# A change to a kernel

A Trainium2 kernel in Tile for eight cores. Each change is traced through the code before it is run; then its result is given, and at the end why.

## The inputs

From the reference program:

~~~python
D_MODEL = 1024
BATCH = 1
SEQ = 128
DEPTH = 1
DEC_BATCH = 1
DEC_SEQ = 1024
PAST_LEN = 256
GRID_W = 64
CONV_CH = D_MODEL
CONV_W = 31
CONV_PAD = CONV_W // 2
RET_HEADS = 4
RET_DK = 256
RET_DV = 512
RET_QK_W = RET_HEADS * RET_DK
RET_V_W = RET_HEADS * RET_DV
CHUNK = 128
MLP_W = 4 * D_MODEL
PROJ_W = 2 * CONV_CH + 2 * RET_QK_W + 2 * RET_V_W + 2 * D_MODEL
ROPE_BASE = 10000.0
EPS = 1e-6
kernel_name = "hybrid_conformer_retention_dit_step"
_drawn_inputs = setup_float32
def setup_float32(seed: int = 0) -> dict:
    key = jax.random.key(0)
    ks = jax.random.split(key, 24)
    f32 = jnp.float32
    def nrm(k, shape, scale):
        return jax.random.normal(k, shape, f32) * scale
    base_logit = jnp.log(2.0 ** (5.0 + jnp.arange(RET_HEADS, dtype=f32)) - 1.0)
    return {
        "x_prompt": nrm(ks[0], (BATCH, SEQ, D_MODEL), 1.0),
        "x_sample": nrm(ks[1], (DEC_BATCH, DEC_SEQ, D_MODEL), 1.0),
        "c": nrm(ks[2], (DEC_BATCH, D_MODEL), 1.0),
        "state_ret": nrm(ks[3], (DEC_BATCH, DEPTH, 2, RET_HEADS, RET_DK, RET_DV), 0.05),
        "c_ctx": nrm(ks[4], (D_MODEL,), 1.0),
        "norm1_g": 1.0 + nrm(ks[5], (DEPTH, D_MODEL), 0.02),
        "norm2_g": 1.0 + nrm(ks[6], (DEPTH, D_MODEL), 0.02),
        "w_mod": nrm(ks[7], (DEPTH, D_MODEL, 6 * D_MODEL), D_MODEL ** -0.5),
        "b_mod": nrm(ks[8], (DEPTH, 6 * D_MODEL), 0.02),
        "w_in": nrm(ks[9], (DEPTH, D_MODEL, PROJ_W), D_MODEL ** -0.5),
        "conv_dw": nrm(ks[10], (DEPTH, CONV_W, CONV_CH), CONV_W ** -0.5),
        "conv_b": nrm(ks[11], (DEPTH, CONV_CH), 0.02),
        "conv_norm_g": 1.0 + nrm(ks[12], (DEPTH, CONV_CH), 0.02),
        "w_conv_out": nrm(ks[13], (DEPTH, CONV_CH, D_MODEL), CONV_CH ** -0.5),
        "ret_decay_logit": base_logit[None, None, :] + nrm(ks[14], (DEPTH, 2, RET_HEADS), 0.1),
        "w_ret_out": nrm(ks[15], (DEPTH, RET_V_W, D_MODEL), RET_V_W ** -0.5),
        "w_out": nrm(ks[16], (DEPTH, D_MODEL, D_MODEL), D_MODEL ** -0.5),
        "w_mlp1": nrm(ks[17], (DEPTH, D_MODEL, MLP_W), D_MODEL ** -0.5),
        "w_mlp2": nrm(ks[18], (DEPTH, MLP_W, D_MODEL), MLP_W ** -0.5),
        "final_norm_g": 1.0 + nrm(ks[19], (D_MODEL,), 0.02),
    }
def setup_float32(seed=0):
    import zlib
    import numpy as np
    out = dict(_drawn_inputs(seed))
    spreads = {}
    factors = {'state_ret': 200.0,
     'norm1_g': 4.45,
     'norm2_g': 9.152,
     'conv_b': 8.0,
     'conv_norm_g': 69.12,
     'final_norm_g': 19.579}
    for name, (base, spread) in spreads.items():
        noise = np.random.default_rng([zlib.crc32(name.encode()), seed]).standard_normal(out[name].shape)
        drawn = base * np.exp(spread * noise) if base else spread * noise
        out[name] = __import__('jax').numpy.asarray(drawn.astype(out[name].dtype))
    for name, factor in factors.items():
        out[name] = (out[name] * factor).astype(out[name].dtype)
    return out
def setup_inputs():
    return {k: jnp.asarray(v).astype(jnp.bfloat16) for k, v in setup_float32(0).items()}
~~~

## The kernel

This version passes the check below. Parts that the changes do not touch are left out, as marked.

~~~python
import ml_dtypes
import numpy as np
from concourse import mybir, bass
from concourse.libnrt import PhysicalAddress, get_dma_mask_from_physical, logical_to_physical_core_id
G = [list(range(8))]
# ... lines 6 to 34 stand in the diff
        "c": (None, ALLAX),
        "c_ctx": (ALLAX,),
        "w_mod": (None, ALLAX, None),
        "conv_dw": (None, None, ALLAX),
# ... lines 39 to 42 left out
def _tables():
# ... lines 44 to 52 left out
    idx = np.concatenate([
        np.maximum(d, 0), np.maximum(-d, 0), (d >= 0) * 1.0, (d <= 0) * 1.0,
        np.broadcast_to(i + 1, (128, 128)), np.broadcast_to(128 - i, (128, 128)),
# ... lines 56 to 58 left out
    return cs.astype(ml_dtypes.bfloat16), idx.astype(ml_dtypes.bfloat16)
def kernel(tc, ins, outs):
    nc = tc.nc
    bf = mybir.dt.bfloat16
    f32 = mybir.dt.float32
# ... lines 64 to 74 stand in the diff
    cs_d = nc.inline_tensor(cs_np, name="ropetab")
    idx_d = nc.inline_tensor(idx_np, name="idxtab")
    pid = nc.sync.partition_id()
    w_in = ins["w_in"][0].rearrange("(k p) n -> p k n", p=128)
    def act(out, in_, func, **kw):
        return nc.scalar.activation(out, in_, func, **kw)
    from contextlib import ExitStack
    with ExitStack() as es:
# ... lines 83 to 85 left out
        def al(name, shape, dt, s0, s1):
            n = 4 if dt == f32 else 2
            for d in shape[1:]:
                n *= d
            n = (n + 31) // 32 * 32
            off = OFF[name]
            return arena.tile(shape, dt, name=name, offset=off)
        ps = es.enter_context(tc.psum_pool(name="ps", bufs=8))
        def psum(shape, dt=f32):
            return ps.tile(shape, dt, name="mm", tag="mm")
        magr = al("magr", [128, 8, 32], f32, 0, 0)
        mbgr = al("mbgr", [128, 8, 64], f32, 0, 8)
# ... lines 98 to 104 stand in the diff
            replica_groups=G,
            shared_outs=[magr[:], mbgr[:], a_r[:], y_r[:], rg_r[:], bg_r[:], kr[:], qr[:]],
            sems=8))
        cc = ccg.__enter__()
# ... lines 109 to 111 left out
        def a2a(i, out, src):
            inc = cc.remote_dma_broadcast_einops(out, src, remote_sem=cc.sems[i], rearrange="R P S F -> S P R F")
            cc.wait_inc(cc.sems[i], inc, acquire=[out])
# ... lines 115 to 132 left out
        wz = al("wz", [128, 512], bf, 0, 0)
        nc.vector.memset(wz[:], 1.0)
        cT = al("cT", [128, 2], bf, 0, 0)
        nc.scalar.dma_start(out=cT[:, 0:1], in_=ins["c"][0].rearrange("(p o) -> p o", o=1))
        nc.scalar.dma_start(out=cT[:, 1:2], in_=ins["c_ctx"].rearrange("(p o) -> p o", o=1))
        wmod = al("wmod", [128, 2048], bf, 0, 0)
        wmodb = al("wmodb", [128, 4096], bf, 0, 4)
        nc.sync.dma_start(out=wmod[:], in_=ins["w_mod"][0, :, 0:2048])
        xts = []
# ... lines 142 to 148 left out
        identb = al("identb", [128, 128], bf, 0, 14)
        nc.scalar.dma_start(out=identb[:], in_=idx_d[:, 772:900])
        vec = al("vec", [112, 128], bf, 0, 0)
        for lo, hi, ap in ((0, 48, ins["b_mod"][0]), (48, 56, ins["norm1_g"][0]), (56, 64, ins["norm2_g"][0]),
                           (64, 72, ins["conv_norm_g"][0]), (72, 80, ins["final_norm_g"])):
# ... lines 154 to 156 left out
        idx = al("idx", [128, 772], bf, 0, 1)
        dl = al("dl", [128, 2], bf, 0, 1)
        nc.gpsimd.dma_start(out=dl[:], in_=ins["ret_decay_logit"][0].rearrange("a b -> b a").broadcast_to([128, 2]))
        nc.scalar.preload_act_table_set("natural_log_exp_and_others")
        ones = al("ones", [128, 128], bf, 0, 14)
        nc.gpsimd.memset(ones[:], 1.0)
        epst = al("epst", [128, 1], f32, 0, 14)
# ... lines 164 to 172 left out
        ce = al("ce", [128, 2], f32, 0, 0)
# ... lines 174 to 176 left out
        csil = al("csil", [128, 2], bf, 0, 4)
        nc.vector.tensor_tensor(csil[:], ce[:], cT[:], ALU.mult)
        def modmm(wm, n, nm):
            p = psum([128, 512])
            for k in range(n):
                nc.tensor.matmul(p[:, 2 * k:2 * k + 2], lhsT=wm[:, k * 128:(k + 1) * 128], rhs=csil[:], start=True, stop=True)
            m = al(nm, [128, 2 * n], f32, 0, 8)
            nc.vector.tensor_copy(m[:], p[:, 0:2 * n])
            return m
        ss = al("ss", [128, 9], f32, 0, 0)
        rr = al("rr", [128, 9], f32, 0, 0)
        jks = [al(f"junk{q}", [128, 1024], bf, 0, 0) for q in range(4)]
        dgr = al("dgr", [128, 9, 128], bf, 0, 0)
        xhT = al("xhT", [128, 8, T], bf, 0, 7)
# ... lines 191 to 219 left out
        cst = al("cst", [128, 2, 512], bf, 0, 3)
# ... lines 221 to 224 left out
        for dr in range(2):
# ... lines 226 to 229 left out
        def load_cols(w, kt, ncol, c0, a, b, wt=None):
            wt = wtile(a, b) if wt is None else wt
            wv = wt[:].rearrange("p (k n) -> p k n", k=kt)
            nc.sync.dma_start(out=wv, in_=w.rearrange("(k p) n -> p k n", p=128)[:, :, c0:c0 + ncol])
            return wv
        def load_w2(cs, a):
            r = []
            for c in cs:
                wt = wtile(a, 13)
                wv = wt[:].rearrange("p (k n) -> p k n", k=16)
                kk, cc_ = (c % 2) * 16, (c // 2) * 256
                nc.sync.dma_start(out=wv, in_=ins["w_mlp2"][0].rearrange("(k p) n -> p k n", p=128)[:, kk:kk + 16, cc_:cc_ + 256])
                r.append(wv)
            return r
        vT = al("vT", [128, 112], f32, 0, 14)
# ... lines 245 to 255 left out
        lg = al("lg", [128, 2], f32, 0, 1)
        tmp2 = al("tmp2", [128, 2], f32, 0, 1)
        dlf = al("dlf", [128, 2], f32, 0, 1)
        dwh = al("dwh", [128, 31], f32, 0, 7)
        nc.vector.tensor_scalar(dwh[:], vT[:, 81:112], 0.5, None, ALU.mult)
        mkdiag(0, 4)
        magf = al("magf", [128, 32], f32, 0, 0)
        A1 = al("A1", [128, 8, 2], f32, 0, 0)
        B1 = al("B1", [128, 8, 2], f32, 0, 0)
# ... lines 265 to 267 left out
        mA = magf[:].rearrange("p (n c) -> p n c", c=2)
# ... lines 269 to 271 left out
        def evac(k, dst, p, c):
            if k % 2 == 0:
                nc.vector.tensor_scalar(dst, p, A1[:, k, c:c + 1], B1[:, k, c:c + 1], ALU.mult, ALU.add)
            else:
                act(dst, p, A.Identity, scale=A1[:, k, c:c + 1], bias=B1[:, k, c:c + 1])
        def tr4(t0, k):
            p = psum([128, 512])
            for q in range(4):
                nc.tensor.matmul(p[:, q * 128:(q + 1) * 128], lhsT=xts[t0 + q][:, k * 128:(k + 1) * 128], rhs=dgr[:, t0 + q], start=True, stop=True)
            evac(k, xhT[:, k, t0 * 128:t0 * 128 + 512], p[:], 0)
        CH = [(0, 512), (512, 512), (1024, 128)]
        def proj1(wv, c0, ch, cb):
            t0, n = CH[ch]
# ... lines 285 to 291 left out
        gt = al("gt", [128, T], bf, 0, 4)
        aT = al("aT", [128, T], bf, 0, 7)
        def ugate(ch):
            proj1(wAv, 128, ch, lambda p, t0, n: act(gt[:, t0:t0 + n], p, A.Tanh, scale=0.5))
        def uval(ch):
            proj1(wAv, 0, ch, lambda p, t0, n: nc.vector.scalar_tensor_tensor(aT[:, t0:t0 + n], gt[:, t0:t0 + n], 1.0, p, ALU.add, ALU.mult))
# ... lines 298 to 305 left out
        def qkprompt(dst, c0, scl):
            p = psum([128, 512])
            for k in range(8):
                nc.tensor.matmul(p[:, 0:128], lhsT=wBv[:, k, bass.ds(par * 128 + c0, 128)], rhs=xhT[:, k, 1024:1152], start=(k == 0), stop=(k == 7))
            act(dst[:, 1024:1152], p[:, 0:128], A.Copy, scale=scl)
# ... lines 311 to 313 left out
        def rope(dst, raw, tt):
# ... lines 315 to 317 left out
            nc.vector.tensor_tensor(dst[:, 512:1024], tt[2][:], tt[3][:], ALU.add)
        def chunk(recv, d, n):
            if n == 8:
                return recv[:, d, 1024:1152]
# ... lines 322 to 329 stand in the diff
            return kx8[:, dr] if n == 8 else kx[dr][:, n]
        def vproj(t):
            p = psum([128, 512])
            for k in range(8):
                nc.tensor.matmul(p[:, 0:256], lhsT=xhT[:, k, t * 128:(t + 1) * 128], rhs=wAv[:, k, 256:512], start=(k == 0), stop=(k == 7))
            act(vat(t), p[:, 0:256], A.Copy)
        rawk = al("rawk", [128, 2, 512], bf, 0, 1)
        for k in range(8):
            tr4(0, k)
        nc.vector.tensor_copy(dlf[:], dl[:])
        nc.vector.scalar_tensor_tensor(tmp2[:], dlf[:], -1.0, dlf[:], ALU.mult, ALU.max)
# ... lines 341 to 348 stand in the diff
        sq_act(6)
        sq_dve(7)
        rstd1(4, 8)
        sq_act(8)
# ... lines 353 to 384 stand in the diff
            t0, n, w = SEG[g]
            return ap[:, t0:t0 + n].rearrange("p (r w) -> p r w", w=w)
        def span(t, g):
            s_ = t - 15
            return s_, max(0, -s_), SEG[g][2] - max(0, s_)
        def dtap(g, i):
            t0, n, w = SEG[g]
            av, accv = tapview(aT, g), tapview(acc, g)
            t = DVE_TAPS[g][i]
            s_, lo, hi = span(t, g)
            if s_ == 0:
                nc.vector.tensor_scalar(acc[:, t0:t0 + n], aT[:, t0:t0 + n], dwh[:, t:t + 1], cbv, ALU.mult, ALU.add)
            else:
                nc.vector.scalar_tensor_tensor(accv[:, :, lo:hi], av[:, :, lo + s_:hi + s_], dwh[:, t:t + 1], accv[:, :, lo:hi], ALU.mult, ALU.add)
        def dtaps(g, i0, i1):
            for i in range(i0, i1):
                dtap(g, i)
        acc2 = [al(f"accp{g}", [128, SEG[g][1]], f32, (1, 4, 4)[g], 7) for g in range(3)]
        def ptaps(g, i0, i1):
            t0, n, w = SEG[g]
            av = tapview(aT, g)
            accv = acc2[g][:].rearrange("p (r w) -> p r w", w=w)
            if i0 == 0:
                nc.gpsimd.memset(acc2[g][:], 0.0)
            for t in POOL_TAPS[g][i0:i1]:
                s_, lo, hi = span(t, g)
                pr_ = tmpp.tile([128, 512], bf, name="prod", bufs=3)
# ... lines 412 to 437 stand in the diff
        nc.gpsimd.tensor_copy(wC[0:1, 0:1], ko[0:1, 1023:1024])
        wCv = wC[:].rearrange("p (k n) -> p k n", k=8)
        nc.sync.dma_start(out=wCv[:, :, 0:256], in_=w_in[:, :, bass.ds(pid * 256 + 6144, 256)])
        nc.sync.dma_start(out=wCv[:, :, 256:512], in_=w_in[:, :, bass.ds(pid * 256 + 8192, 256)])
        xo = al("xo", [128, 1024], bf, 1, 5)
# ... lines 443 to 459 stand in the diff
                nc.tensor.transpose(p[:, d * 128:(d + 1) * 128], chunk(kr, d, n), identb[:])
            nc.vector.tensor_scalar(kat(0, n), p[:, 0:256], kdec[:, 0:1], None, ALU.mult)
            if n % 2:
                nc.vector.tensor_scalar(kat(1, n), p[:, 0:256], kdec[:, 1:2], None, ALU.mult)
            else:
                act(kat(1, n), p[:, 0:256], A.Copy, scale=kdec[:, 1:2])
        def supd(dr, n, last=True):
            p = psum([128, 2, 256])
            for d in range(2):
                nc.tensor.matmul(p[:, d], lhsT=kat(dr, n)[:, d * 128:(d + 1) * 128], rhs=vat(n), start=last or d == 0, stop=last, skip_group_check=not last)
            return p
# ... lines 471 to 486 left out
        rawq = al("rawq", [128, 2, 512], bf, 3, 3)
        ttq = [al(f"ttq{q}", [128, 512], bf, 3, 3) for q in range(4)]
        qo = al("qo", [128, 1152], bf, 3, 4)
# ... lines 490 to 510 left out
        PT = al("PT", [128, 9, 128], bf, 4, 6)
        def qxmul(hf, dr):
            eng = (nc.gpsimd, nc.vector)[dr]
            eng.tensor_tensor(
                qd_T[dr][:, hf].rearrange("p d (n i) -> p (d n) i", i=128), qr[:, hf, 0:1024].rearrange("p (m i) -> p m i", i=128),
                qdec[dr][:].unsqueeze(1).broadcast_to([128, 8, 128]), ALU.mult)
        def scores(ns):
            for n in ns:
                p = psum([128, 512])
                for d in range(2):
                    nc.tensor.matmul(p[:, 0:128], lhsT=chunk(kr, d, n), rhs=chunk(qr, d, n), start=(d == 0), stop=(d == 1))
                nc.vector.tensor_tensor(PT[:, n], p[:, 0:128], M[:], ALU.mult)
        ptaps(1, 0, 1)
        qxmul(0, 0)
# ... lines 525 to 551 stand in the diff
        xT = al("xT", [128, 8, NT], bf, 5, 11)
        for hf in range(2):
            p = psum([128, 4, 256], bf)
# ... lines 555 to 568 stand in the diff
                mms = [(vat(n)[:, e * 128:(e + 1) * 128], PT[:, n])]
                if n < 8:
                    for dr in range(2):
                        for d in range(2):
                            mms.append((Sb[dr][n][:, d, e * 128:(e + 1) * 128], qd_T[dr][:, n // 4, d, (n % 4) * 128:(n % 4 + 1) * 128]))
                for q, (l, r) in enumerate(mms):
# ... lines 575 to 582 stand in the diff
        a2a(3, y_r[:], y_s[:].rearrange("p s e t -> p s (e t)"))
        w1a = wtile(7, 12)
        nc.gpsimd.tensor_copy(w1a[0:1, 0:1], y_s[0:1, 7, 1, 143:144])
        rg_s = al("rg_s", [128, 8, 2, 144], bf, 7, 7)
        bg_s = al("bg_s", [128, 8, 2, 144], bf, 7, 7)
        sqa = al("sqa", [128, 8, NT], bf, 7, 9)
        ra = al("ra", [128, NT], bf, 7, 9)
        an = al("an", [128, 8, NT], bf, 7, 9)
        sqy = al("sqy", [128, 16, NT], bf, 7, 8)
        mu = al("mu", [128, 4, NT], f32, 7, 8)
# ... lines 593 to 599 stand in the diff
            p = psum([128, 512])
            for k in range(8):
                nc.tensor.matmul(p[:, 0:n], lhsT=wCv[:, k, c0 + e * 128:c0 + e * 128 + 128], rhs=xhT[:, k, t0:t0 + n], start=(k == 0), stop=(k == 7))
            return p
        def gate_ev(p, dst, fn, scl, e, ch):
            t0, n = CH[ch]
            if ch < 2:
                act(dst[:, t0 // 128:t0 // 128 + 4, e, 0:128], p[:, 0:n].rearrange("p (s i) -> p s i", i=128), fn, scale=scl)
            else:
                act(dst[:, :, e, 128:144], p[:, 0:n].rearrange("p (s i) -> p s i", i=16), fn, scale=scl)
        def rg_gate(e, ch):
            gate_ev(gate_mm(0, e, ch), rg_s, A.Silu, 1.0, e, ch)
        def bg_gate(e, ch):
            gate_ev(gate_mm(256, e, ch), bg_s, A.Tanh, 0.5, e, ch)
        def rstd(dst, src, scale, tmp):
            act(tmp, src, A.Ln, scale=scale, bias=epst[:])
            act(dst, tmp, A.Exp, scale=-0.5)
        yv = y_r[:].rearrange("p r (e t) -> p (r e) t", t=NT)
        bshape = [128, 4, 4, NT]
        y4 = yv.rearrange("p (h k) t -> p h k t", h=4)
# ... lines 620 to 626 stand in the diff
            w1.append(load_cols(ins["w_mlp1"][0], 8, 512, c * 512, 7, 12, wt))
# ... lines 628 to 642 stand in the diff
            for q in range(2):
                hh = hp * 2 + q
                for k in range(4):
                    nc.tensor.matmul(pm[:, q, 0:NT], lhsT=ones[:], rhs=yv[:, hh * 4 + k], start=(k == 0), stop=(k == 3))
                for k in range(4):
                    nc.tensor.matmul(pq[:, q, 0:NT], lhsT=ones[:], rhs=sqy[:, hh * 4 + k], start=(k == 0), stop=(k == 3))
            m_ = mu[:, hp * 2:hp * 2 + 2]
            r_ = rs[:, hp * 2:hp * 2 + 2]
            nc.vector.tensor_scalar(m_, pm[:, :, 0:NT], 1.0 / 512, None, ALU.mult)
            nc.vector.tensor_copy(mub[:, hp * 2:hp * 2 + 2], m_)
            nc.vector.tensor_tensor(r_, m_, m_, ALU.mult)
            nc.vector.scalar_tensor_tensor(r_, pq[:, :, 0:NT], 1.0 / 512, r_, ALU.mult, ALU.subtract)
            nc.vector.tensor_scalar(r_, r_, 0.0, None, ALU.max)
        rg_gate(1, 1)
# ... lines 657 to 680 stand in the diff
        for k in range(8):
            act(an2[:, k], an[:, k], A.Silu, scale=gcn[:, k:k + 1])
        nc.scalar.preload_act_table_set(NLE)
        mbf = al("mbf", [128, 64], f32, 7, 14)
        nc.vector.tensor_reduce(mbf[:], mbgr[:].rearrange("p r f -> p f r"), axis=AX.X, op=ALU.add)
        mB = mbf[:].rearrange("p (n c) -> p n c", c=2)
        mB2 = al("mB2", [128, 32, 2], f32, 7, 14)
        nc.vector.tensor_tensor(mB2[:], mB, vT[:, 16:48].unsqueeze(2).broadcast_to([128, 32, 2]), ALU.add)
        A2 = al("A2", [128, 8, 2], f32, 7, 14)
        nc.vector.scalar_tensor_tensor(A2[:], mB2[:, 16:24], 1.0, bc2(g2n), ALU.add, ALU.mult)
        G1h = al("G1h", [128, 8, 2], f32, 7, 14)
        nc.vector.tensor_scalar(G1h[:], mB2[:, 0:8], 0.5, None, ALU.mult)
        B2 = mB2[:, 8:16]
        G2 = mB2[:, 24:32]
        SP = ((0, 0, 128), (1, 128, 144))
        G1f = al("G1f", [128, 8, NT], f32, 8, 11)
        A2f = al("A2f", [128, 8, NT], f32, 8, 11)
        B2f = al("B2f", [128, 8, NT], bf, 8, 11)
        for dst, src in ((G1f, G1h[:]), (A2f, A2[:]), (B2f, B2)):
# ... lines 700 to 706 stand in the diff
                for k in range(16):
# ... lines 708 to 735 stand in the diff
        hid = [al(f"hid{g}", [128, 32, NH[g]], bf, 11, 13) for g in range(2)]
        r2f = al("r2f", [128, NT], f32, 11, 11)
        r2 = al("r2", [128, NT], bf, 11, 11)
        x2A = al("x2A", [128, 8, NT], bf, 11, 11)
        xg2 = al("xg2", [128, 8, NT], f32, 11, 11)
        ht = al("ht", [128, 8, NT], bf, 11, 11)
        def wout_mm(g, n0, n1):
            a, b, segs = HALF[g]
            w = b - a
            p = psum([128, 4, 128])
            for n in range(n0, n1):
                for k in range(8):
                    nc.tensor.matmul(p[:, n - n0, 0:w], lhsT=wo[n // 4][:, k, (n % 4) * 128:(n % 4 + 1) * 128], rhs=z[:, k, a:b], start=(k == 0), stop=(k == 7))
            return p
        def wout_ev(g, p, n0, n1):
            a, b, segs = HALF[g]
            ks = slice(n0, n1)
            nc.vector.tensor_tensor(xg2[:, ks, a:b], p[:, 0:n1 - n0, 0:b - a], G1f[:, ks, a:b], ALU.mult)
            nc.vector.tensor_tensor(x2[:, ks, a:b], xg2[:, ks, a:b], xT[:, ks, a:b], ALU.add)
            act(sq2[:, ks, a:b], x2[:, ks, a:b], A.Square)
        def scale2(g, n0, n1):
            a, b, segs = HALF[g]
            nc.vector.tensor_tensor(x2A[:, n0:n1, a:b], x2[:, n0:n1, a:b], A2f[:, n0:n1, a:b], ALU.mult)
        def norm2(g):
            a, b, segs = HALF[g]
            w = b - a
            p = psum([128, 512])
            for k in range(8):
                nc.tensor.matmul(p[:, 0:w], lhsT=ones[:], rhs=sq2[:, k, a:b], start=(k == 0), stop=(k == 7))
            rstd(r2[:, a:b], p[:, 0:w], 1.0 / 1024, r2f[:, a:b])
            for q in range(2):
                ks = slice(q * 4, q * 4 + 4)
                nc.vector.tensor_tensor(ht[:, ks, a:b], x2A[:, ks, a:b], r2[:, a:b].unsqueeze(1).broadcast_to([128, 4, w]), ALU.mult)
                nc.vector.tensor_tensor(h2[g][:, ks], ht[:, ks, a:b], B2f[:, ks, a:b], ALU.add)
        def mlp1(g, n0=0, n1=32):
            w = NH[g]
            for n in range(n0, n1):
                p = psum([128, 512])
                for k in range(8):
                    nc.tensor.matmul(p[:, 0:w], lhsT=w1[n // 4][:, k, (n % 4) * 128:(n % 4 + 1) * 128], rhs=h2[g][:, k], start=(k == 0), stop=(k == 7))
                rl = tmpp.tile([128, 80], bf, name="rl", bufs=4)
                act(rl[:, 0:w], p[:, 0:w], A.Relu)
# ... lines 778 to 793 stand in the diff
        fr = [al(f"fr{g}", [NH[g], 8, 1024], bf, 12, 14) for g in range(2)]
        nc.gpsimd.memset(st_r[:].rearrange("p a b -> p (a b)").bitcast(f32), 0.0)
        for g in range(2):
            nc.gpsimd.memset(fr[g][:].rearrange("p a b -> p (a b)").bitcast(f32), 0.0)
        cc2 = es.enter_context(tc.collective(replica_groups=G, shared_outs=[st_r[:], fr[0][:], fr[1][:]], sems=3))
# ... lines 799 to 813 left out
        for R in range(8):
            hh, hf = R // 2, R % 2
# ... lines 816 to 824 left out
        def mlp2(g):
            a, b, segs = HALF[g]
# ... lines 827 to 836 left out
        def final(g):
# ... lines 838 to 849 left out
            lo = 64 * (1 - g)
# ... lines 851 to 859 left out
~~~

## The check

Each version is built for the chip and then run in the instruction-level simulator with its race detector on. The run must end, and the outputs must be finite and agree with the reference within bounds. A version can fail by a data race, a semaphore race, a deadlock, NaN or inf, wrong values, a read of memory that it has not written, or a refusal by the build. The simulator fills memory that was never written with NaN and refuses most reads of bytes that still belong to an earlier tile. Tile gives a tile its slot at its first write; tiles of one tag take their slots in the order in which the code first writes them, while other ready work may be reordered; a deadlock over slots is found when the kernel is built.

## Change 1, to the kernel above

~~~diff
--- before.py
+++ after.py
@@ -6,29 +6,29 @@
 H2 = ("core_a", "core_b")
 ALLAX = ("core_a", "core_b", "hbm")
 OFF = {
-    'magr': 112416, 'mbgr': 174656, 'a_r': 127008, 'y_r': 199360, 'rg_r': 157248, 'bg_r': 18976, 'kr': 170048, 'qr': 152128,
-    'wz': 80640, 'cT': 512, 'wmod': 74496, 'wmodb': 49952, 'xt0': 38176, 'xt1': 31008, 'xt2': 33056, 'xt3': 108320,
-    'identb': 49696, 'vec': 44224, 'idx': 66784, 'dl': 44832, 'ones': 108064, 'epst': 129312, 'w1': 58144, 'ce': 44192,
-    'csil': 48704, 'ss': 0, 'rr': 43552, 'junk0': 98080, 'junk1': 26912, 'junk2': 70400, 'junk3': 28960, 'dgr': 23584,
-    'xhT': 544, 'mA': 48800, 'xt4': 68352, 'xt5': 110368, 'xt6': 93664, 'xt7': 72448, 'xt8': 91616, 'w2': 83424,
-    'cst': 36128, 's0_0': 82400, 's0_1': 196288, 'vT': 66336, 'lg': 96, 'tmp2': 44864, 'dlf': 64, 'dwh': 49440,
-    'magf': 384, 'A1': 44512, 'B1': 43616, 'gt': 95776, 'aT': 104992, 'v': 148032, 'v8': 48928, 'kx8': 203968,
-    'rawk': 78592, 'diag': 45344, 'M': 47904, 'mt0': 43680, 'mt1': 81664, 'kdec': 44480, 'sdec': 48416, 'qd0': 48448,
-    'qd1': 128, 'acc': 100384, 'accp0': 93728, 'accp1': 91680, 'accp2': 44832, 'ttk0': 42528, 'ttk1': 25888, 'ttk2': 116512,
-    'ttk3': 35104, 'ko': 40224, 'w3': 108320, 'xo': 23584, 'xop': 29728, 'w4': 186048, 'w5': 161856, 'w6': 137536,
-    'kx0': 76000, 'kx1': 131392, 'gS0': 197312, 'gS1': 129344, 'rawq': 25632, 'ttq0': 35104, 'ttq1': 28704, 'ttq2': 34080,
-    'ttq3': 27680, 'qo': 31776, 'w7': 116512, 'w8': 176704, 'w9': 66784, 'Sb0_0': 136512, 'Sb1_0': 184896, 'Sb0_1': 74976,
-    'Sb1_1': 130368, 'qx0': 87520, 'qx1': 83424, 'PT': 80096, 'Sb0_2': 198336, 'Sb1_2': 135488, 'Sb0_3': 42016, 'Sb1_3': 194240,
-    'Sb0_4': 39968, 'Sb1_4': 124704, 'mB': 44576, 'Sb0_5': 125728, 'Sb1_5': 195264, 'Sb0_6': 43040, 'Sb1_6': 40992, 'a_s': 62752,
-    'xT': 145728, 'w10': 23584, 'w11': 31776, 'y_s': 95776, 'w12': 49952, 'rg_s': 39968, 'bg_s': 58144, 'sqa': 194240,
-    'ra': 0, 'an': 152640, 'sqy': 148032, 'mu': 46496, 'mub': 184896, 'rs': 124704, 'rsb': 45344, 'an2': 154944,
-    'yb': 170048, 'w13': 83424, 'w14': 129344, 'w15': 75232, 'w16': 99872, 'w17': 108320, 'w18': 91680, 'w19': 58144,
-    'mbf': 288, 'mB2': 74976, 'A2': 91616, 'G1h': 196544, 'G1f': 39968, 'A2f': 544, 'B2f': 9760, 'zA': 148032,
-    'z': 5152, 'zt': 12064, 'sout': 137536, 'w20': 66784, 'w21': 180800, 'w22': 164416, 'w23': 156224, 'w24': 148032,
-    'w25': 116512, 'w26': 196608, 'w27': 172608, 'x2': 140864, 'sq2': 12064, 'h2_0': 139584, 'h2_1': 188992, 'hid0': 190016,
-    'hid1': 124704, 'r2f': 18976, 'r2': 0, 'x2A': 19552, 'xg2': 14368, 'ht': 7456, 'st_r': 16928, 'fr0': 33312,
-    'fr1': 544, 'xg0': 49952, 'xg1': 51232, 'sq3_0': 56352, 'sq3_1': 57632, 'r3_0': 32, 'r3_1': 0, 'fo0': 52256,
-    'fo1': 54304,
+    'magr': 60416, 'mbgr': 131392, 'a_r': 168640, 'y_r': 97344, 'rg_r': 101952, 'bg_r': 43520, 'kr': 175680, 'qr': 137536,
+    'wz': 33728, 'cT': 33568, 'wmod': 83008, 'wmodb': 145216, 'xt0': 23040, 'xt1': 58368, 'xt2': 25216, 'xt3': 18944,
+    'identb': 18688, 'vec': 34752, 'idx': 77120, 'dl': 41504, 'ones': 18432, 'epst': 194944, 'w1': 50176, 'ce': 33536,
+    'csil': 72480, 'ss': 25152, 'rr': 25088, 'junk0': 29312, 'junk1': 31360, 'junk2': 75072, 'junk3': 20992, 'dgr': 72768,
+    'xhT': 0, 'mA': 171456, 'xt4': 27264, 'xt5': 65792, 'xt6': 37408, 'xt7': 48128, 'xt8': 39456, 'w2': 88128,
+    'cst': 80960, 's0_0': 130240, 's0_1': 165952, 'vT': 203424, 'lg': 42560, 'tmp2': 37376, 'dlf': 43104, 'dwh': 129088,
+    'magf': 33600, 'A1': 33472, 'B1': 33408, 'gt': 111168, 'aT': 115776, 'v': 133440, 'v8': 194432, 'kx8': 144192,
+    'rawk': 63744, 'diag': 69632, 'acc': 106560, 'accp0': 127040, 'accp1': 122688, 'accp2': 170944, 'M': 71936, 'mt0': 42592,
+    'mt1': 68864, 'kdec': 72448, 'sdec': 122176, 'qd0': 70656, 'qd1': 72512, 'ttk0': 35328, 'ttk1': 67840, 'ttk2': 36352,
+    'ttk3': 41536, 'ko': 61440, 'w3': 27136, 'xo': 59392, 'xop': 180288, 'w4': 18944, 'w5': 186240, 'w6': 154432,
+    'kx0': 171584, 'kx1': 65536, 'gS0': 85056, 'gS1': 129216, 'rawq': 48128, 'ttq0': 83008, 'ttq1': 113472, 'ttq2': 58368,
+    'ttq3': 84032, 'qo': 61440, 'w7': 194976, 'w8': 72768, 'w9': 35328, 'Sb0_0': 118080, 'Sb1_0': 96320, 'Sb0_1': 70912,
+    'Sb1_1': 163904, 'qx0': 80960, 'qx1': 90432, 'PT': 88128, 'Sb0_2': 120128, 'Sb1_2': 121152, 'mB': 162624, 'Sb0_3': 87104,
+    'Sb1_3': 142144, 'Sb0_4': 143168, 'Sb1_4': 164928, 'Sb0_5': 162880, 'Sb1_5': 64512, 'Sb0_6': 86080, 'Sb1_6': 119104, 'a_s': 124736,
+    'xT': 152128, 'w10': 48128, 'w11': 56320, 'y_s': 111168, 'w12': 177984, 'rg_s': 164032, 'bg_s': 118080, 'sqa': 147520,
+    'ra': 133440, 'an': 136032, 'sqy': 138336, 'mu': 145216, 'mub': 142944, 'rs': 133728, 'rsb': 162880, 'an2': 149824,
+    'yb': 171584, 'w13': 80960, 'w14': 89152, 'w15': 64576, 'w16': 106560, 'w17': 114752, 'w18': 27136, 'w19': 122944,
+    'mbf': 131136, 'mB2': 203168, 'A2': 64512, 'G1h': 186176, 'G1f': 288, 'A2f': 4896, 'B2f': 11808, 'zA': 139584,
+    'z': 159040, 'zt': 154432, 'w20': 194976, 'w21': 131392, 'w22': 72768, 'w23': 97344, 'x2': 164160, 'sq2': 9504,
+    'h2_0': 16384, 'h2_1': 105536, 'hid0': 168768, 'hid1': 173888, 'r2f': 14112, 'r2': 0, 'x2A': 37376, 'xg2': 145216,
+    'ht': 39680, 'sout': 35328, 'w24': 53760, 'w25': 18944, 'w26': 186240, 'w27': 155968, 'st_r': 37376, 'fr0': 139584,
+    'fr1': 0, 'xg0': 32576, 'xg1': 27136, 'sq3_0': 31296, 'sq3_1': 30208, 'r3_0': 31264, 'r3_1': 31232, 'fo0': 16384,
+    'fo1': 28160,
 }
 def input_shard_spec():
     return {
@@ -64,11 +64,11 @@
     A = mybir.ActivationFunctionType
     ALU = mybir.AluOpType
     AX = mybir.AxisListType
-    PE_MIN = [14, 3, 7, 11, 21, 25]
-    REST = [t for t in range(31) if t not in PE_MIN and t != 15]
-    PE_TAPS = [PE_MIN + REST[:4], PE_MIN, PE_MIN]
-    POOL_TAPS = [REST[4:11], REST[14:], REST[16:]]
-    DVE_TAPS = [[15] + REST[11:], [15] + REST[:14], [15] + REST[:16]]
+    PE_TAPS = [14, 3, 7, 11]
+    POOL_TAPS = [[0, 5, 9, 13, 17, 20, 24, 28], [0, 3, 5, 8, 10, 13, 14, 17, 20, 22, 24, 26, 28], [0, 3, 7, 11, 14, 17, 20, 24, 28, 30]]
+    DVE_TAPS = [[15] + [t for t in range(31) if t != 15 and t not in POOL_TAPS[0] + PE_TAPS]]
+    DVE_TAPS += [[15] + [t for t in range(31) if t != 15 and t not in POOL_TAPS[g]] for g in (1, 2)]
+    ND = [len(t) for t in DVE_TAPS]
     T = 1152
     EPS = 1e-6
     cs_np, idx_np = _tables()
@@ -98,7 +98,7 @@
         a_r = al("a_r", [128, 8, 144], bf, 0, 9)
         y_r = al("y_r", [128, 8, 288], bf, 0, 8)
         rg_r = al("rg_r", [128, 8, 288], bf, 0, 8)
-        bg_r = al("bg_r", [128, 8, 288], bf, 0, 10)
+        bg_r = al("bg_r", [128, 8, 288], bf, 0, 11)
         kr = al("kr", [128, 2, 1152], bf, 0, 6)
         qr = al("qr", [128, 2, 1152], bf, 0, 6)
         ccg = (tc.collective(
@@ -322,8 +322,8 @@
             o = d * 512 + (n % 4) * 128
             return recv[:, n // 4, o:o + 128]
         v = al("v", [128, 8, 256], bf, 0, 6)
-        v8 = al("v8", [128, 256], bf, 0, 10)
-        kx8 = al("kx8", [128, 2, 256], bf, 2, 10)
+        v8 = al("v8", [128, 256], bf, 0, 11)
+        kx8 = al("kx8", [128, 2, 256], bf, 2, 11)
         def vat(n):
             return v8[:] if n == 8 else v[:, n]
         def kat(dr, n):
@@ -341,8 +341,8 @@
         act(tmp2[:], tmp2[:], A.Exp, scale=-1.0)
         act(tmp2[:], tmp2[:], A.Ln, bias=1.0)
         nc.vector.scalar_tensor_tensor(lg[:], dlf[:], 0.0, tmp2[:], ALU.min, ALU.subtract)
-        diag = al("diag", [128, len(PE_TAPS[0]), 128], bf, 0, 6)
-        for q, t in enumerate(PE_TAPS[0]):
+        diag = al("diag", [128, len(PE_TAPS), 128], bf, 0, 6)
+        for q, t in enumerate(PE_TAPS):
             nc.gpsimd.tensor_scalar(diag[:, q], identb[:], dwh[:, t:t + 1], None, ALU.mult)
         sq_act(4)
         sq_dve(5)
@@ -353,32 +353,6 @@
         rstd1(8, 9)
         mkdiag(4, 9)
         nc.scalar.preload_act_table_set("exp_and_others")
-        ugate(0)
-        uval(0)
-        for k in range(8):
-            tr4(4, k)
-            if k % 2 == 1:
-                vproj(k // 2)
-        for kk in range(2):
-            p = psum([128, 512])
-            for k in range(4):
-                nc.tensor.matmul(p[:, k * 128:(k + 1) * 128], lhsT=xts[8][:, (kk * 4 + k) * 128:(kk * 4 + k + 1) * 128], rhs=dgr[:, 8], start=True, stop=True)
-            for k in range(4):
-                evac(kk * 4 + k, xhT[:, kk * 4 + k, 1024:1152], p[:, k * 128:(k + 1) * 128], 1)
-        M = al("M", [128, 128], f32, 0, 6)
-        mt = [al(f"mt{dr}", [128, 128], f32, 0, 1) for dr in range(2)]
-        qdec = []
-        kdec = al("kdec", [128, 2], f32, 0, 6)
-        sdec = al("sdec", [128, 2], f32, 0, 6)
-        for dr in range(2):
-            act(kdec[:, dr:dr + 1], idx[:, 768 + dr:769 + dr], A.Exp, scale=lg[:, dr:dr + 1])
-            act(sdec[:, dr:dr + 1], idx[:, 770:771], A.Exp, scale=lg[:, dr:dr + 1])
-            act(mt[dr][:], idx[:, dr * 128:(dr + 1) * 128], A.Exp, scale=lg[:, dr:dr + 1])
-            nc.gpsimd.tensor_tensor(mt[dr][:], mt[dr][:], idx[:, 256 + dr * 128:384 + dr * 128], ALU.mult)
-            qd = al(f"qd{dr}", [128, 128], bf, 0, 6)
-            act(qd[:], idx[:, 512 + dr * 128:640 + dr * 128], A.Exp, scale=lg[:, dr:dr + 1])
-            qdec.append(qd)
-        nc.gpsimd.tensor_tensor(M[:], mt[0][:], mt[1][:], ALU.add)
         SEG = ((0, 512, 64), (512, 512, 64), (1024, 128, 128))
         acc = al("acc", [128, T], f32, 0, 7)
         def tapview(ap, g):
@@ -412,26 +386,53 @@
                 prv = pr_[:, 0:n].rearrange("p (r w) -> p r w", w=w)
                 act(prv[:, :, lo:hi], av[:, :, lo + s_:hi + s_], A.Copy, scale=dwh[:, t:t + 1])
                 nc.gpsimd.tensor_tensor(accv[:, :, lo:hi], accv[:, :, lo:hi], prv[:, :, lo:hi], ALU.add)
-        def etaps(g, lo_=0, hi_=99, p=None):
-            t0, n, w = SEG[g]
-            av = tapview(aT, g)
-            p = psum([128, 512]) if p is None else p
-            pv_ = p[:, 0:n].rearrange("p (r w) -> p r w", w=w)
-            taps = PE_TAPS[g]
-            for q, t in list(enumerate(taps))[lo_:hi_]:
-                s_, lo, hi = span(t, g)
-                nc.tensor.matmul(pv_[:, :, lo:hi], lhsT=diag[:, q], rhs=av[:, :, lo + s_:hi + s_], start=(q == 0), stop=(q == len(taps) - 1), skip_group_check=True)
+        def etaps0():
+            av = tapview(aT, 0)
+            p = psum([128, 512])
+            pv_ = p[:].rearrange("p (r w) -> p r w", w=64)
+            for q, t in enumerate(PE_TAPS):
+                s_, lo, hi = span(t, 0)
+                nc.tensor.matmul(pv_[:, :, lo:hi], lhsT=diag[:, q], rhs=av[:, :, lo + s_:hi + s_], start=(q == 0), stop=(q == len(PE_TAPS) - 1), skip_group_check=True)
             return p
         def etaps_add(g, p):
             t0, n, w = SEG[g]
             nc.vector.tensor_tensor(acc[:, t0:t0 + n], acc[:, t0:t0 + n], p[:, 0:n], ALU.add)
+        ugate(0)
+        uval(0)
+        dtap(0, 0)
+        pc0 = etaps0()
+        etaps_add(0, pc0)
+        for k in range(8):
+            tr4(4, k)
+            if k % 2 == 1:
+                vproj(k // 2)
+        for kk in range(2):
+            p = psum([128, 512])
+            for k in range(4):
+                nc.tensor.matmul(p[:, k * 128:(k + 1) * 128], lhsT=xts[8][:, (kk * 4 + k) * 128:(kk * 4 + k + 1) * 128], rhs=dgr[:, 8], start=True, stop=True)
+            for k in range(4):
+                evac(kk * 4 + k, xhT[:, kk * 4 + k, 1024:1152], p[:, k * 128:(k + 1) * 128], 1)
+        M = al("M", [128, 128], f32, 0, 6)
+        mt = [al(f"mt{dr}", [128, 128], f32, 0, 1) for dr in range(2)]
+        qdec = []
+        kdec = al("kdec", [128, 2], f32, 0, 6)
+        sdec = al("sdec", [128, 2], f32, 0, 6)
+        for dr in range(2):
+            act(kdec[:, dr:dr + 1], idx[:, 768 + dr:769 + dr], A.Exp, scale=lg[:, dr:dr + 1])
+            act(sdec[:, dr:dr + 1], idx[:, 770:771], A.Exp, scale=lg[:, dr:dr + 1])
+            act(mt[dr][:], idx[:, dr * 128:(dr + 1) * 128], A.Exp, scale=lg[:, dr:dr + 1])
+            nc.gpsimd.tensor_tensor(mt[dr][:], mt[dr][:], idx[:, 256 + dr * 128:384 + dr * 128], ALU.mult)
+            qd = al(f"qd{dr}", [128, 128], bf, 0, 6)
+            act(qd[:], idx[:, 512 + dr * 128:640 + dr * 128], A.Exp, scale=lg[:, dr:dr + 1])
+            qdec.append(qd)
+        nc.gpsimd.tensor_tensor(M[:], mt[0][:], mt[1][:], ALU.add)
         ttk = [al(f"ttk{q}", [128, 512], bf, 0, 1) for q in range(4)]
         ko = al("ko", [128, 1152], bf, 0, 1)
         qkown(256, 1.0 / 16, rawk, 0)
         rope0(rawk, ttk)
         qkown(256, 1.0 / 16, rawk, 1)
         qkprompt(ko, 256, 1.0 / 16)
-        dtaps(0, 0, 5)
+        dtaps(0, 1, 6)
         rope(ko, rawk, ttk)
         pairx(6, kr, ko[:])
         wC = wtile(1, 7)
@@ -443,17 +444,15 @@
         xop = al("xop", [16, 1024], bf, 1, 5)
         nc.sync.dma_start(out=xo[:], in_=ins["x_sample"][0, bass.ds(pid * 128, 128), :])
         nc.sync.dma_start(out=xop[:], in_=ins["x_prompt"][0, bass.ds(pid * 16, 16), :])
-        wco = [load_cols(ins["w_conv_out"][0], 8, 512, c * 512, 1, 10) for c in range(2)]
+        wco = [load_cols(ins["w_conv_out"][0], 8, 512, c * 512, 1, 11) for c in range(2)]
         wro = [load_cols(ins["w_ret_out"][0], 16, 256, 0, 1, 9)]
         kx = [al(f"kx{dr}", [128, 8, 256], bf, 2, 6) for dr in range(2)]
-        pc0 = etaps(0)
         for t in (7, 6, 5, 4, 8):
             vproj(t)
             if t in (7, 6, 5, 4):
                 ptaps(0, 7 - t, 8 - t)
-        dtaps(0, 5, 14)
-        etaps_add(0, pc0)
-        ptaps(0, 4, 7)
+        dtaps(0, 6, 15)
+        ptaps(0, 4, 8)
         def ktrans(n):
             p = psum([128, 1024], bf)
             for d in range(2):
@@ -525,27 +524,24 @@
         ugate(2)
         uval(2)
         sstep(2)
-        dtaps(1, 0, 1)
-        pc1 = etaps(1, 0, 3)
+        dtaps(0, 15, 16)
+        mB_own = modmm(wmodb, 32, "mB")
         qxmul(0, 1)
+        ktrans(8)
         sstep(3)
         qxmul(1, 0)
         ptaps(1, 1, 3)
-        etaps(1, 3, 6, pc1)
-        etaps_add(1, pc1)
+        scores([8, 3, 4])
         sstep(4)
         qxmul(1, 1)
-        mB_own = modmm(wmodb, 32, "mB")
-        ktrans(8)
-        dtaps(1, 1, 2)
+        dtaps(0, 16, ND[0])
+        dtaps(1, 0, 1)
+        scores([2, 5, 1])
         sstep(5)
+        dtaps(1, 1, 3)
         ptaps(1, 3, 5)
-        pc2 = etaps(2)
-        dtaps(2, 0, 1)
-        scores([8, 3, 4, 2, 5])
-        etaps_add(2, pc2)
+        scores([6, 0, 7])
         sstep(6)
-        scores([1, 6, 0, 7])
         gather(1, mbgr[:], mB_own[:])
         NT = 144
         a_s = al("a_s", [128, 8, 144], bf, 5, 7)
@@ -555,14 +551,18 @@
             for k in range(4):
                 kk = hf * 4 + k
                 nc.tensor.transpose(p[:, k, 0:128], xo[:, kk * 128:(kk + 1) * 128], identb[:])
+            for k in range(4):
+                kk = hf * 4 + k
                 nc.tensor.transpose(p[:, k, 128:144], xop[:, kk * 128:(kk + 1) * 128], identb[0:16, 0:16])
             act(xT[:, hf * 4:hf * 4 + 4], p[:, :, 0:144], A.Copy)
         ptaps(1, 5, 6)
         wo = [load_cols(ins["w_out"][0], 8, 512, c * 512, 6, 11) for c in range(2)]
         y_s = al("y_s", [128, 8, 2, 144], bf, 6, 7)
-        for i in range(2, 15):
+        dtaps(1, 3, 6)
+        for i in range(6, ND[1]):
+            dtap(2, i - 6)
             dtap(1, i)
-            dtap(2, i - 1)
+        nd2 = ND[1] - 6
         for i, n in enumerate([8, 3, 4, 2, 5, 1, 6, 0, 7]):
             p = psum([128, 2, 256])
             for e in range(2):
@@ -575,8 +575,8 @@
                     nc.tensor.matmul(p[:, e, 0:128], lhsT=l, rhs=r, start=(q == 0), stop=(q == len(mms) - 1))
             if n < 8:
                 act(y_s[:, n, :, 0:128], p[:, :, 0:128], A.Copy)
-                if i in (1, 3, 5, 7):
-                    ptaps(1, 6 + i // 2, 7 + i // 2)
+                if 1 <= i <= 7:
+                    ptaps(1, 5 + i, 6 + i)
             else:
                 for e in range(2):
                     act(y_s[:, :, e, 128:144], p[:, e, 0:128].rearrange("p (s i) -> p s i", i=16), A.Copy)
@@ -593,7 +593,7 @@
         mub = al("mub", [128, 4, NT], bf, 7, 8)
         rs = al("rs", [128, 4, NT], f32, 7, 8)
         rsb = al("rsb", [128, 4, NT], bf, 7, 8)
-        an2 = al("an2", [128, 8, NT], bf, 7, 10)
+        an2 = al("an2", [128, 8, NT], bf, 7, 11)
         yb = al("yb", [128, 16, NT], bf, 7, 9)
         def gate_mm(c0, e, ch):
             t0, n = CH[ch]
@@ -620,7 +620,7 @@
         yn = sqy
         yn4 = yn[:].rearrange("p (h k) t -> p h k t", h=4)
         NLE = "natural_log_exp_and_others"
-        w1 = [load_cols(ins["w_mlp1"][0], 8, 512, 0, 7, 12, w1a)]
+        w1 = [load_cols(ins["w_mlp1"][0], 8, 512, 0, 7, 12, w1a), load_cols(ins["w_mlp1"][0], 8, 512, 512, 7, 12)]
         def w1held(c, src, a=7):
             wt = wtile(a, 12)
             nc.gpsimd.tensor_copy(wt[0:1, 0:1], src)
@@ -628,15 +628,10 @@
         for ch in range(3):
             rg_gate(0, ch)
             if ch < 2:
-                ptaps(2, ch * 5, ch * 5 + 5 - ch)
+                ptaps(2, ch * 5, ch * 5 + 5)
+        rg_gate(1, 0)
+        nc.vector.tensor_tensor(sqy[:], yv, yv, ALU.mult)
         nc.gpsimd.tensor_tensor(a_s[:, 0:4, 0:128], acc[:, 0:512].rearrange("p (s i) -> p s i", i=128), acc2[0][:].rearrange("p (s i) -> p s i", i=128), ALU.add)
-        rg_gate(1, 0)
-        dtaps(2, 14, 17)
-        nc.vector.tensor_tensor(sqy[:], yv, yv, ALU.mult)
-        nc.vector.tensor_tensor(a_s[:, 4:8, 0:128], acc[:, 512:1024].rearrange("p (s i) -> p s i", i=128), acc2[1][:].rearrange("p (s i) -> p s i", i=128), ALU.add)
-        nc.vector.tensor_tensor(a_s[:, :, 128:144], acc[:, 1024:1152].rearrange("p (s i) -> p s i", i=16), acc2[2][:].rearrange("p (s i) -> p s i", i=16), ALU.add)
-        a2a(2, a_r[:], a_s[:])
-        w1held(1, a_s[0:1, 7, 143:144])
         for hp in range(2):
             pm = psum([128, 2, 256])
             pq = psum([128, 2, 256])
@@ -657,24 +652,29 @@
         rg_gate(1, 2)
         a2a(4, rg_r[:], rg_s[:].rearrange("p s e t -> p s (e t)"))
         w1held(2, rg_s[0:1, 7, 1, 143:144])
-        w1.append(load_cols(ins["w_mlp1"][0], 8, 512, 3 * 512, 7, 12))
         nc.vector.tensor_tensor(yn4, y4, mub[:].unsqueeze(2).broadcast_to(bshape), ALU.subtract)
+        dtaps(2, nd2, ND[2])
+        nc.vector.tensor_tensor(a_s[:, 4:8, 0:128], acc[:, 512:1024].rearrange("p (s i) -> p s i", i=128), acc2[1][:].rearrange("p (s i) -> p s i", i=128), ALU.add)
+        nc.vector.tensor_tensor(a_s[:, :, 128:144], acc[:, 1024:1152].rearrange("p (s i) -> p s i", i=16), acc2[2][:].rearrange("p (s i) -> p s i", i=16), ALU.add)
+        a2a(2, a_r[:], a_s[:])
+        w1held(3, a_s[0:1, 7, 143:144])
+        pb0 = gate_mm(256, 0, 0)
+        nc.scalar.preload_act_table_set(NLE)
+        rstd(rsb[:], rs[:], 1.0, rs[:])
+        gate_ev(pb0, bg_s, A.Tanh, 0.5, 0, 0)
+        nc.vector.tensor_tensor(yn4, yn4, rsb[:].unsqueeze(2).broadcast_to(bshape), ALU.mult)
+        nc.vector.tensor_tensor(yb[:], yn[:], rg_r[:].rearrange("p r (e t) -> p (r e) t", t=NT), ALU.mult)
         nc.vector.tensor_tensor(sqa[:], a_r[:], a_r[:], ALU.mult)
-        pb0 = gate_mm(256, 0, 0)
+        bg_gate(0, 1)
+        bg_gate(0, 2)
+        for ch in range(3):
+            bg_gate(1, ch)
         pas = psum([128, 512])
         for k in range(8):
             nc.tensor.matmul(pas[:, 0:NT], lhsT=ones[:], rhs=sqa[:, k], start=(k == 0), stop=(k == 7))
         nc.scalar.preload_act_table_set(NLE)
-        rstd(rsb[:], rs[:], 1.0, rs[:])
         rstd(ra[:], pas[:, 0:NT], 1.0 / 1024, rs[:, 0])
-        gate_ev(pb0, bg_s, A.Tanh, 0.5, 0, 0)
-        nc.vector.tensor_tensor(yn4, yn4, rsb[:].unsqueeze(2).broadcast_to(bshape), ALU.mult)
         nc.vector.tensor_tensor(an[:], a_r[:], ra[:].unsqueeze(1).broadcast_to([128, 8, NT]), ALU.mult)
-        nc.vector.tensor_tensor(yb[:], yn[:], rg_r[:].rearrange("p r (e t) -> p (r e) t", t=NT), ALU.mult)
-        bg_gate(0, 1)
-        bg_gate(0, 2)
-        for ch in range(3):
-            bg_gate(1, ch)
         a2a(5, bg_r[:], bg_s[:].rearrange("p s e t -> p s (e t)"))
         w1held(4, bg_s[0:1, 7, 1, 143:144], 8)
         w1 += [load_cols(ins["w_mlp1"][0], 8, 512, c * 512, 8, 12) for c in range(5, 8)]
@@ -700,7 +700,7 @@
             for c, u, e in SP:
                 nc.gpsimd.tensor_copy(dst[:, :, u:e], src[:, :, c:c + 1].broadcast_to([128, 8, e - u]))
         bgv = bg_r[:].rearrange("p r (e t) -> p (r e) t", t=NT)
-        zA = al("zA", [128, 8, NT], f32, 9, 10)
+        zA = al("zA", [128, 8, NT], f32, 9, 11)
         for n2 in range(4):
             p = psum([128, 2, 256])
             for q in range(2):
@@ -708,28 +708,25 @@
                     nc.tensor.matmul(p[:, q, 0:NT], lhsT=wro[n2][:, k, q * 128:(q + 1) * 128], rhs=yb[:, k], start=(k == 0), stop=(k == 15))
             nc.vector.scalar_tensor_tensor(zA[:, 2 * n2:2 * n2 + 2], bgv[:, 8 + 2 * n2:10 + 2 * n2], 1.0, p[:, :, 0:NT], ALU.add, ALU.mult)
         z = al("z", [128, 8, NT], bf, 10, 11)
-        zt = al("zt", [128, 8, NT], f32, 10, 10)
-        def zsum(n0, nn):
-            nc.vector.tensor_tensor(z[:, n0:n0 + nn], zt[:, n0:n0 + nn], zA[:, n0:n0 + nn], ALU.add)
-        for n0, nn in ((0, 2), (2, 2), (4, 2), (6, 1), (7, 1)):
-            p = psum([128, 2, 256])
-            for q in range(nn):
-                n = n0 + q
-                for k in range(8):
-                    nc.tensor.matmul(p[:, q, 0:NT], lhsT=wco[n // 4][:, k, (n % 4) * 128:(n % 4 + 1) * 128], rhs=an2[:, k], start=(k == 0), stop=(k == 7))
-            nc.vector.scalar_tensor_tensor(zt[:, n0:n0 + nn], bgv[:, n0:n0 + nn], 1.0, p[:, 0:nn, 0:NT], ALU.add, ALU.mult)
-            if n0 > 0:
-                zsum(*last)
-            last = (n0, nn)
-        zsum(*last)
-        sout = al("sout", [128, 2, 2, 256], bf, 10, 14)
-        for dr in range(2):
-            p = supd(dr, 8)
-            act(sout[:, dr], p[:], A.Copy)
-        ccg.__exit__(None, None, None)
-        w2 = load_w2(range(0, 8), 11)
         HALF = ((64, 144, ((0, 64, 128), (1, 128, 144))), (0, 64, ((0, 0, 64),)))
         NH = (80, 64)
+        zt = al("zt", [128, 8, NT], f32, 10, 11)
+        def conv_mm(g, n0, n1):
+            a, b, segs = HALF[g]
+            p = psum([128, 4, 128])
+            for n in range(n0, n1):
+                for k in range(8):
+                    nc.tensor.matmul(p[:, n - n0, 0:b - a], lhsT=wco[n // 4][:, k, (n % 4) * 128:(n % 4 + 1) * 128], rhs=an2[:, k, a:b], start=(k == 0), stop=(k == 7))
+            return p
+        def conv_ev(g, p, n0, n1):
+            a, b, segs = HALF[g]
+            nc.vector.scalar_tensor_tensor(zt[:, n0:n1, a:b], bgv[:, n0:n1, a:b], 1.0, p[:, 0:n1 - n0, 0:b - a], ALU.add, ALU.mult)
+            nc.vector.tensor_tensor(z[:, n0:n1, a:b], zt[:, n0:n1, a:b], zA[:, n0:n1, a:b], ALU.add)
+        for n0, n1 in ((0, 4), (4, 6), (6, 8)):
+            conv_ev(0, conv_mm(0, n0, n1), n0, n1)
+        conv_ev(1, conv_mm(1, 0, 4), 0, 4)
+        ccg.__exit__(None, None, None)
+        w2 = load_w2(range(0, 4), 11)
         x2 = al("x2", [128, 8, NT], f32, 11, 13)
         sq2 = al("sq2", [128, 8, NT], bf, 11, 11)
         h2 = [al(f"h2_{g}", [128, 8, NH[g]], bf, 11, 12) for g in range(2)]
@@ -778,16 +775,21 @@
                 nc.vector.tensor_tensor(hid[g][:, n], rl[:, 0:w], rl[:, 0:w], ALU.mult)
         for n0, n1 in ((0, 4), (4, 6), (6, 8)):
             wout_ev(0, wout_mm(0, n0, n1), n0, n1)
+        pzb = conv_mm(1, 4, 8)
+        sout = al("sout", [128, 2, 2, 256], bf, 10, 14)
+        for dr in range(2):
+            p = supd(dr, 8)
+            act(sout[:, dr], p[:], A.Copy)
+        conv_ev(1, pzb, 4, 8)
         scale2(0, 0, 4)
         scale2(0, 4, 8)
-        pb = [wout_mm(1, 0, 4)]
         norm2(0)
-        pb.append(wout_mm(1, 4, 8))
         for q in range(2):
-            wout_ev(1, pb[q], q * 4, q * 4 + 4)
+            wout_ev(1, wout_mm(1, q * 4, q * 4 + 4), q * 4, q * 4 + 4)
             scale2(1, q * 4, q * 4 + 4)
         mlp1(0, 0, 8)
         norm2(1)
+        w2 += load_w2(range(4, 8), 12)
         msch.__exit__(None, None, None)
         mlp1(0, 8, 32)
         st_r = al("st_r", [128, 8, 1024], bf, 12, 14)
~~~

### Trace

**Step 1. The hunks.**
- `OFF`: all arena byte offsets are redrawn.
- Taps: `PE_MIN`/`REST` go. `PE_TAPS` becomes the flat list `[14, 3, 7, 11]`, and `POOL_TAPS`, `DVE_TAPS` and `ND` are new.
- `bg_r`, `v8`, `kx8`, `an2`, `zA`, `wco`: the last stage argument moves from 10 to 11.
- `diag`: 4 matrices instead of 10.
- Prologue: `ugate(0)`, `uval(0)`, the `tr4` loop and the decay tables move below the tap helpers. `etaps` becomes `etaps0`, for segment 0 only, evacuated at once by `etaps_add(0, pc0)`. One bank of PSUM tag `mm`.
- Tap schedule for segments 0, 1 and 2; `pc1` and `pc2` go; `ktrans(8)`, `modmm` and `scores` move.
- `xT` transposes split into two loops.
- `w1` weight tiles: block 1 loads at once, block 3 is now the held one.
- `a2a(2)` moves after `a2a(4)`; `pas`/`ra` move after the `bg_gate` calls.
- Conv output by halves (`conv_mm`, `conv_ev`), one half after `ccg.__exit__`; `w2` loads in two parts; `sout` later.

**Step 2. Is each tap applied once?**
Segment 0: the pool list has 8 taps, PE has 4, so DVE has 31 − 1 − 12 = 18 plus tap 15, and `ND[0]` = 19. The calls are `dtap(0, 0)`, `dtaps(0, 1, 6)`, `(0, 6, 15)`, `(0, 15, 16)`, `(0, 16, ND[0])`: 0 to 18, each once. Pool: `7 - t` for t = 7 to 4 gives 0 to 3, then `ptaps(0, 4, 8)`.
Segment 1: 13 pool taps, `ND[1]` = 18. DVE runs 0, 1–2, 3–5, then the loop 6 to 17. Pool runs 0, 1–2, 3–4, 5, then `ptaps(1, 5 + i, 6 + i)` for i = 1 to 7, which is 6 to 12.
Segment 2: 10 pool taps, `ND[2]` = 21. The loop does `dtap(2, 0)` to `dtap(2, 11)`, `nd2` = 12, and then 12 to 20. Pool does 0–4 and 5–9. Every tap occurs once.

**Step 3. Do `dtap(0, 0)` and `etaps0` find their operands?**
`aT[:, 0:512]` is written by `uval(0)` just before. `dwh` and `diag` are written earlier. `diag` is sized `len(PE_TAPS)` = 4 and indexed 0 to 3. `acc[:, 0:512]` is fully written by the `s_ == 0` branch of tap 15, ahead of `etaps_add` in the code. `cbv` is set in a part left out. The SBUF operands close.

**Step 4. Which PSUM columns does `etaps0` write?**
The lines are:
`s_, lo, hi = span(t, 0)` and `nc.tensor.matmul(pv_[:, :, lo:hi], ... start=(q == 0), ...)`, with `return s_, max(0, -s_), SEG[g][2] - max(0, s_)` and row width w = 64.
- q = 0, t = 14: s_ = −1, lo = 1, hi = 64. Columns 1..63 of each of the 8 rows, start=True.
- q = 1, t = 3: s_ = −12, lo = 12, hi = 64.
- q = 2, t = 7: s_ = −8, lo = 8, hi = 64.
- q = 3, t = 11: s_ = −4, lo = 4, hi = 64.

All four shifts are negative, so the union is columns 1..63. Column 0 of each row, that is p columns 0, 64, 128, ..., 448, is named by no matmul. Does the start flag fill them? The Trainium skill's PSUM page says that `first_mm` clears the written bits over the bank and not the data, and that bytes the matmul does not write keep what they held.

**Step 5. Was that column covered before the change?**
The old segment 0 list was `PE_MIN + REST[:4]`, which holds 21 and 25. Tap 21 has s_ = 6, lo = 0, hi = 58: it names column 0 and, the bit there being clear, overwrites. Tap 25 (s_ = 10, columns 0..53) then adds. So the old bank was complete; with 21 and 25 gone, nothing writes those eight columns.

**Step 6. Does anything read them?**
`etaps_add(0, pc0)` runs `nc.vector.tensor_tensor(acc[:, t0:t0 + n], acc[:, t0:t0 + n], p[:, 0:n], ALU.add)` with t0 = 0 and n = 512. It reads all 512 columns, the eight unwritten ones included. No memset of `p` stands between `p = psum([128, 512])` and the add. The tile is one of 8 slots under tag `mm`, and earlier tiles such as `modmm`, `tr4` and `proj1` outputs have used those banks. The bytes are therefore an earlier tile's, or never written if the bank was so far untouched at those columns. Either way this is a read of data that the present tile never wrote. It depends on no timing: the add is unconditional on every core.

**Step 7. The remaining places, briefly.**
- Conv halves: `conv_mm(0, ...)` gives p[128, 4, 128] f32, 2048 bytes, one bank. Each n completes its 8 matmuls before the next starts, so a clear of the bank's bits harms no open group. `conv_ev` reads 0:80 of each 128, all written. `z[:, :, 64:144]` is complete before `wout_mm(0, ...)`. Half 1 is written for n 0..3 before the exit and n 4..7 by `conv_ev(1, pzb, 4, 8)` before `wout_mm(1, ...)`. Closed by program order under Tile's dependency tracking.
- `conv_ev(1, pzb, 4, 8)` reads `bgv`, a view of the shared output `bg_r`, after `ccg.__exit__`. What the exit does to `bg_r` is not printed; this remains open.
- `w1` order: list indices are 0, 1, held 2, held 3, held 4, then 5 to 7, which matches `w1[n // 4]`. The old block 1 gate becomes a block 3 gate on `a_s`.
- `w2`: entries 4 to 7 are appended after `mlp1(0, 0, 8)`; the printed code before that does not read them.
- `xT`: the split loops write the same columns 0:144 of each k, and the ACT copy reads only those.
- `a2a(2)`: it uses `cc.sems[2]`, its own semaphore, so the later place mixes no counts. All `a_s` parts are written above it, and `sqa` reads `a_r` below it.
- `ra`: `rs[:, 0]` is reused as temporary after `rsb` has been computed from `rs`; the order in the code holds.

**Step 8. Weighing.**
The fault of steps 4 to 6 is certain on every schedule and is met in the prologue, right after the first projection, long before the exit question of step 7. Finite stale values or NaN would be its consequences, but the simulator refuses a read of an earlier tile's bytes, so the read itself comes first. The forecast is a failure at the read of p columns 0, 64, ..., 448 by `etaps_add(0, pc0)`.

Verdict before the run: it reads memory that it has not written, or goes out of bounds (chance of passing: 3 in 100).

### Result

The version read memory that it had not written, or went out of bounds.

~~~text
concourse.bass_interp.WorkerFailure: Worker process crashed during simulation: 1 (exit code 1), 2 (exit code 1), 3 (exit code 1), 4 (exit code 1), 5 (exit code 1), 6 (exit code 1), 7 (exit code 1), 8 (exit code 1)
Worker 1 raised RuntimeError: Attempt to read data for psum tensor mm_370 (id: 14) accessed memory that's potentially conflicting with
- mm_290 (line 95, id: 7)
(The other workers' errors are in this exception's `raised`, and on stderr.)
~~~

## Trying a fix

Steps 4 to 6 found this: likely mm_370 is the bank `etaps_add(0, pc0)` reads in full, and mm_290 an earlier `mm` tile of line 95 whose bytes remain in row column 0. The repair needs a non-negative shift in `PE_TAPS`; 21 supplies it without another matmul.

~~~diff
--- before.py
+++ after.py
@@ -65,5 +65,5 @@
     ALU = mybir.AluOpType
     AX = mybir.AxisListType
-    PE_TAPS = [14, 3, 7, 11]
+    PE_TAPS = [14, 3, 7, 21]
     POOL_TAPS = [[0, 5, 9, 13, 17, 20, 24, 28], [0, 3, 5, 8, 10, 13, 14, 17, 20, 22, 24, 26, 28], [0, 3, 7, 11, 14, 17, 20, 24, 28, 30]]
     DVE_TAPS = [[15] + [t for t in range(31) if t != 15 and t not in POOL_TAPS[0] + PE_TAPS]]
~~~

Tap 14 writes columns 1..63 and tap 21 writes 0..57, so all 512 columns of `p` are written before the add. `POOL_TAPS[0]` holds neither 11 nor 21, and the computed DVE list takes 11, so `ND[0]` stays 19 and each tap occurs once. No space total moves. The remaining risk is a hidden second fault: the read of `bg_r` after the exit, or the redrawn offsets. Chance of passing: 77 in 100.

The patched version passed the check.

The run confirms that with `PE_TAPS = [14, 3, 7, 21]` the refused read is gone and no second fault shows in the simulator; the patched version was not run on a chip. The patch cures the fault and keeps four PE taps; it gives up only tap 11 on the PE, which DVE takes over. "The repair needs a non-negative shift" is too strong: an add narrowed to columns 1..63 would also avoid the read.

## Why change 1 failed

The deciding rule is on the PSUM page of the Trainium skill: a matmul with `first_mm` clears the written bits over the bank, not the data, and bytes that it does not write keep their old data. Before the change taps 21 and 25, both with lo = 0, protected column 0 of each row. A chip would add an earlier tile's values into `acc`: harmed too, though not run.

The trace in hindsight. Steps 4 to 6 decided it, and the message and the run of the patched version bear them out. A false phrase stands in step 1: "one half after `ccg.__exit__`"; only blocks 4 to 7 of the second half, `conv_ev(1, pzb, 4, 8)`, come after the exit, as step 7 itself says. Where step 1 calls `POOL_TAPS` and `DVE_TAPS` new, only their contents are; of the three names only `ND` is new. Step 1 also says that all arena offsets are redrawn, but `r2` stays at 0. The tap counts 19, 18 and 21 recount correctly, and the patched version keeps them. Step 6 left open whether the bytes were an earlier tile's or never written; the message settles the former. The doubt in step 7 about reading `bgv` after the exit rested on unprinted behaviour; the patched version keeps that line and passed the check, which settles nothing about the chip. The reading of `w2` and the definition of `cbv` rested on left-out lines.

To carry over. When the taps of a shifted matmul accumulation change, take the union of the columns written by all taps and compare it with the columns that the evacuation reads: the start flag clears written bits, not data.
